# A change to a kernel

A Trainium2 kernel in Tile. Each change is traced through the code before it is run; then its result is given, and at the end why.

## The inputs

From the reference program:

~~~python
D_MODEL = 2048
BATCH = 1
SEQ = 512
DEPTH = 1
DEC_BATCH = 8
DEC_SEQ = 1
PAST_LEN = 2048
PAGE_SIZE = 128
N_META = 16
HEAD_DIM = 64
N_Q_HEADS = 16
N_KV_HEADS = 4
Q_PER_KV = N_Q_HEADS // N_KV_HEADS
ATTN_WIDTH = N_Q_HEADS * HEAD_DIM
KV_WIDTH = N_KV_HEADS * HEAD_DIM
WINDOW = 128
BLOCK = 128
ROPE_THETA = 10000.0
SSM_WIDTH = D_MODEL // 2
SSM_GROUP = 16
N_SSM_GROUPS = SSM_WIDTH // SSM_GROUP
SSM_STATE = 64
EPS = 1e-6
Q_END = ATTN_WIDTH
K_END = Q_END + KV_WIDTH
V_END = K_END + KV_WIDTH
ZA_END = V_END + ATTN_WIDTH
U_END = ZA_END + SSM_WIDTH
ZS_END = U_END + SSM_WIDTH
GA_END = ZS_END + D_MODEL
IN_WIDTH = GA_END + D_MODEL
IN_SPLITS = (Q_END, K_END, V_END, ZA_END, U_END, ZS_END, GA_END)
kernel_name = "hybrid_swa_sink_s5_meta_decode_step"
~~~

The reference program's inputs, by name, type and shape:

~~~text
x_prompt: float32 [1, 512, 2048]
x_sample: float32 [8, 1, 2048]
cache_win_k: float32 [1, 8, 128, 4, 64]
cache_win_v: float32 [1, 8, 128, 4, 64]
cache_meta_k: float32 [1, 8, 16, 4, 64]
cache_meta_v: float32 [1, 8, 16, 4, 64]
state_ssm_re: float32 [1, 8, 64, 64]
state_ssm_im: float32 [1, 8, 64, 64]
meta_tokens: float32 [16, 2048]
norm_gain: float32 [1, 2048]
w_in: float32 [1, 2048, 8704]
q_norm_gain: float32 [1, 64]
k_norm_gain: float32 [1, 64]
sinks: float32 [1, 16]
a_re: float32 [1, 64, 64]
a_im: float32 [1, 64, 64]
log_dt: float32 [1, 64]
b_re: float32 [1, 64, 64, 16]
b_im: float32 [1, 64, 64, 16]
c_re: float32 [1, 64, 16, 64]
c_im: float32 [1, 64, 16, 64]
d_skip: float32 [1, 1024]
w_glu: float32 [1, 1024, 1024]
b_glu: float32 [1, 1024]
w_attn_out: float32 [1, 1024, 2048]
w_ssm_out: float32 [1, 1024, 2048]
w_out: float32 [1, 2048, 2048]
~~~

## The kernel

This version passes the check below. Parts that the changes do not touch are left out, as marked.

~~~python
import math
from contextlib import ExitStack
import numpy as np
import concourse.bass as bass
import concourse.tile as tile
from concourse import mybir
F32 = mybir.dt.float32
F32R = mybir.dt.float32r
I32 = mybir.dt.int32
AF = mybir.ActivationFunctionType
ALU = mybir.AluOpType
AX = mybir.AxisListType
P = 128
L = 66
NB = 2
NC = 132
CH = 268
def bc(ap, axis, n):
    a = ap.unsqueeze(axis)
    s = list(a.shape)
    s[axis] = n
    return a.to_broadcast(s)
class OnPool:
    def __init__(self, nc, tmp):
        self.e, self.tmp = nc.gpsimd, tmp
    def __getattr__(self, name):
        return getattr(self.e, name)
    def scalar_tensor_tensor(self, out, in0, scalar, in1, op0, op1):
        n = int(np.prod(out.shape[1:]))
        t = self.tmp.tile([P] + list(out.shape[1:]), F32, name=f"st{n}")
        self.e.tensor_scalar(out=t, in0=in0, scalar1=scalar, scalar2=None, op0=op0)
        self.e.tensor_tensor(out=out, in0=t, in1=in1, op=op1)
def acc_exp(v, pool, out, x, n):
    c = pool.tile([P, n], F32, name="ex_c")
    k = pool.tile([P, n], F32, name="ex_k")
    r = pool.tile([P, n], F32, name="ex_r")
    q = pool.tile([P, n], F32, name="ex_q")
    ki = pool.tile([P, n], I32, name="ex_i")
# ... lines 39 to 51 left out
def cmul(v, pool, out, a, br, bi, sh, tag):
    n = int(np.prod(sh))
    pat = {1: "p (r a) -> p r a", 2: "p (r a b) -> p r a b"}[len(sh)]
    kw = dict(zip("ab", sh))
    t1 = pool.tile([P, 2 * n], F32, name=tag + "1").rearrange(pat, r=2, **kw)
    t2 = pool.tile([P, 2 * n], F32, name=tag + "2").rearrange(pat, r=2, **kw)
    v.tensor_tensor(out=t1, in0=a, in1=bc(br, 1, 2), op=ALU.mult)
    v.tensor_tensor(out=t2, in0=a, in1=bc(bi, 1, 2), op=ALU.mult)
    v.tensor_tensor(out=out[:, 0], in0=t1[:, 0], in1=t2[:, 1], op=ALU.subtract)
    v.tensor_tensor(out=out[:, 1], in0=t1[:, 1], in1=t2[:, 0], op=ALU.add)
KEPT = (("prm", (3, 32)), ("lam", (2, 32)), ("lamp", (2, 4, 32)), ("Fk", (8, 32)), ("nF", (2, 32)), ("r4", (32,)),
        ("T6", (2, 32, 6)), ("T11", (2, 32, 11)), ("car", (2, 32)))
NKEPT = sum(int(np.prod(s)) for _, s in KEPT)
def shaped(ap, sh):
    n = "abc"[:len(sh)]
    return ap if len(sh) == 1 else ap.rearrange(f"p ({' '.join(n)}) -> p {' '.join(n)}", **dict(zip(n, sh)))
class Places:
    def __init__(self, flats, spots):
        self.free, self.spots, self.at = [[f, 0] for f in flats], dict(spots), {}
    def take(self, n):
        for f in self.free:
            if f[1] + n <= f[0].shape[1]:
                f[1] += n
                return f[0][:, f[1] - n:f[1]]
        raise ValueError("no place")
    def tile(self, shape, dt, name=None):
        n = int(np.prod(shape[1:]))
        if name not in self.at:
            spot = self.spots.get(name)
            if spot:
                base, o = spot
                if base not in self.at:
                    self.at[base] = self.take(self.spots[base, "size"])
                self.at[name] = self.at[base][:, o:]
            else:
                self.at[name] = self.take(n)
        t = self.at[name][:, 0:n]
        return shaped(t if dt == F32 else t.bitcast(dt), shape[1:])
# ... lines 90 to 103 left out
def kept(ap):
    r, o = {}, 0
    for nm, sh in KEPT:
        n = int(np.prod(sh))
        r[nm] = shaped(ap[:, o:o + n], sh)
        o += n
    r["Fre"], r["nFre"], r["nFim"] = r["Fk"][:, 0], r["nF"][:, 0], r["nF"][:, 1]
    return r
def ssm_prep(nc, K, tmp, psum, dram, R, ident, a_prm, later):
# ... lines 113 to 116 left out
    m2 = tmp.tile([P, 32], F32, name="m2")
    t = tmp.tile([P, 32], F32, name="th")
# ... lines 119 to 126 left out
    dt = tmp.tile([P, 32], F32, name="dt")
    acc_exp(v, tmp, dt, ldt, 32)
    yield 3.0
    x = tmp.tile([P, 32], F32, name="xr")
    v.tensor_tensor(out=x, in0=are, in1=dt, op=ALU.mult)
    rho = tmp.tile([P, 32], F32, name="rho")
    acc_exp(v, tmp, rho, x, 32)
    th = tmp.tile([P, 32], F32, name="th")
# ... lines 135 to 137 left out
    n = tmp.tile([P, 2, 32], F32, name="sc_n")
    k = tmp.tile([P, 2, 32], F32, name="sc_k")
    r = tmp.tile([P, 2, 32], F32, name="sc_r")
    s = tmp.tile([P, 2, 32], F32, name="sc_s")
    q = tmp.tile([P, 2, 32], F32, name="sc_q")
# ... lines 143 to 164 left out
    e1 = tmp.tile([P, 2, 32], F32, name="e1")
# ... lines 166 to 169 left out
    g = tmp.tile([P, 2, 32], F32, name="f_g")
    v.tensor_scalar(out=g[:, 0], in0=lam[:, 0], scalar1=1.0, scalar2=None, op0=ALU.subtract)
    v.tensor_copy(out=g[:, 1], in_=lam[:, 1])
    naim = tmp.tile([P, 32], F32, name="f_n")
    v.tensor_scalar(out=naim, in0=aim, scalar1=-1.0, scalar2=None, op0=ALU.mult)
    Fq = tmp.tile([P, 2, 32], F32, name="f_q")
# ... lines 176 to 191 left out
    def norm(z, sh, tag):
        nn = int(np.prod(sh))
        a = tmp.tile([P, 2 * nn], F32, name=tag + "a").rearrange("p (r a) -> p r a", r=2)
        zz = z.rearrange("p r a b -> p r (a b)") if len(sh) == 2 else z
        v.tensor_tensor(out=a, in0=zz, in1=zz, op=ALU.mult)
        v.tensor_tensor(out=a[:, 0], in0=a[:, 0], in1=a[:, 1], op=ALU.add)
        v.tensor_scalar(out=a[:, 0], in0=a[:, 0], scalar1=-0.5, scalar2=1.5, op0=ALU.mult, op1=ALU.add)
        v.tensor_tensor(out=zz, in0=zz, in1=bc(a[:, 0], 1, 2), op=ALU.mult)
    def powers(tab, z, cnt, tag):
# ... lines 201 to 203 left out
        for i in range(3):
            nz = tmp.tile([P, 2, 32], F32, name=f"{tag}z{i}")
# ... lines 206 to 220 left out
    for n in ("z2", "z4"):
        nz = tmp.tile([P, 2, 32], F32, name=n)
# ... lines 223 to 225 left out
    Z = tmp.tile([P, 2, 32], F32, name="Z")
    cmul(v, tmp, Z, zs[2], zs[1][:, 0], zs[1][:, 1], (32,), "c32_")
    Zs = yield from powers(T11, Z, 11, "zb")
    c = tmp.tile([P, 2, 32], F32, name="zc")
    c2 = tmp.tile([P, 2, 32], F32, name="zc2")
# ... lines 231 to 238 left out
    ft = psum.tile([P, 512], F32, name="tr")
    fts = tmp.tile([P, 2, P], F32, name="fts")
    with later():
        for h in range(2):
            nc.tensor.transpose(out=ft[:, 128 * h:128 * h + 128], in_=Fk[:, 4 * h:4 * h + 4].rearrange("p k a -> p (k a)"),
                                identity=ident)
    yield 0.0
    yield None
    nc.scalar.copy(out=fts.rearrange("p h s -> p (h s)"), in_=ft[:, 0:256])
    FD = dram.tile([8, 32, P], F32, name="FD")
# ... lines 249 to 251 left out
def ssm_states(nc, cst, pool, R, a_h0):
    v = nc.vector
    A0, N0 = (cst.tile([P, 32, 2, 8], F32, name=n) for n in ("A0", "N0"))
    nc.sync.dma_start(out=A0, in_=a_h0)
    R["A0"], R["N0"] = A0, N0
    R["sst"] = cst.tile([P, 32, 2, 8], F32, name="sst")
    R["pst"] = cst.tile([P, 32, 2], F32, name="pst")
# ... lines 259 to 262 left out
    t1, t2 = (pool.tile([P, 2, 512], F32, name=n, bufs=1)[:, 0].rearrange("p (a r s) -> p a r s", a=32, r=2) for n in ("rt1", "rt2"))
# ... lines 264 to 269 left out
def ssm_consts(nc, pool, dram, R, D, ub, a_bT, a_bN, a_cT, e32, d_skip, later, free):
    v = nc.vector
    ps = slice(4 * ub, 4 * ub + 4)
    f4 = pool.tile([P, 2, 512], F32, name="f4", bufs=1)
    for j in range(4):
        row = R["FD"][3 - j::4, ps, :].rearrange("i a s -> i (a s)").unsqueeze(0).to_broadcast([32, 2, 512])
        nc.sync.dma_start(out=f4[32 * j:32 * j + 32], in_=row)
    bN = pool.tile([P, 4, 2, 32], F32, name="bN", bufs=1)
    nc.sync.dma_start(out=bN, in_=a_bN[:, ps])
    c = pool.tile([P, 4, 2, 32], F32, name="c", bufs=1)
# ... lines 280 to 282 left out
    t1 = pool.tile([P, 4, 2, 4, 32], F32, name="ct1", bufs=1)
    t2 = pool.tile([P, 4, 2, 4, 32], F32, name="ct2", bufs=1)
    s1 = pool.tile([P, 4, 2, 32], F32, name="s1", bufs=1)
    s2 = pool.tile([P, 4, 2, 32], F32, name="s2", bufs=1)
    bb = pool.tile([P, 4, 2, 32], F32, name="bb", bufs=1)
    def times(dst, src, x):
        nc.scalar.activation(out=dst, in_=src, func=AF.Copy, scale=x)
# ... lines 290 to 296 left out
    for r, t in ((0, t1), (1, t2)):
        for k in range(4):
            for a in range(4):
                times(t[:, a, :, k], c[:, a], R["lamp"][:, r, k, 4 * ub + a:4 * ub + a + 1])
            if k % 2:
                yield 0.0
                yield None
    while not free():
        yield None
    B = pool.tile([P, 2, 512], F32, name="B")
    nc.sync.dma_start(out=B, in_=a_bT[ub])
    CL = pool.tile([P, 4, 2, 5, 32], F32, name="CL")
    nc.scalar.copy(out=CL[:, :, :, 0], in_=c)
    yield 0.0
    yield None
    r1 = pool.tile([P, 2, 512], F32, name="rt1", bufs=1)
    r2 = pool.tile([P, 2, 512], F32, name="rt2", bufs=1)
# ... lines 314 to 321 left out
    yield 0.6
    v.tensor_tensor(out=CL[:, :, 0, 1:5], in0=t1[:, :, 0], in1=t2[:, :, 1], op=ALU.subtract)
    v.tensor_tensor(out=CL[:, :, 1, 1:5], in0=t1[:, :, 1], in1=t2[:, :, 0], op=ALU.add)
    D["CL"] = CL
    yield 1.4
    yield None
    kp = R["kp"]
    with later():
        for a in range(4):
            for i in range(2):
                nc.tensor.matmul(kp[32 * a:32 * a + 32, 0:P], lhsT=bb[:, a, i], rhs=CL[:, a, i, 0:4],
# ... lines 333 to 335 left out
    k0 = pool.tile([P, P], F32, name="k0", bufs=1)
    nc.scalar.copy(out=k0[:, 32:P], in_=kp[:, 32:P])
    v.scalar_tensor_tensor(out=k0[:, 0:32], in0=e32, scalar=d_skip[:, ub:ub + 1], in1=kp[:, 0:32], op0=ALU.mult, op1=ALU.add)
    kD = dram.tile([P, P], F32, name="kD4", bufs=2)
# ... lines 340 to 343 left out
    tab = pool.tile([P, 2, 4, L], F32, name="tab")
    x = R["T11"][:, :, ps]
    y = R["T6"][:, :, ps]
    t1 = pool.tile([P, 4, 11, 6], F32, name="rt1", bufs=1)
    t2 = pool.tile([P, 4, 11, 6], F32, name="rt2", bufs=1)
    tv = tab.rearrange("p r a (i j) -> p r a i j", j=6)
    def outer(dst, i, j):
        v.tensor_tensor(out=dst, in0=bc(x[:, i], 3, 6), in1=bc(y[:, j], 2, 11), op=ALU.mult)
# ... lines 352 to 366 left out
def ssm_load(nc, U, uD):
    src = uD.rearrange("(a q) c -> q a c", a=4)
    for r in range(4):
        s, c = divmod(r, 2)
        rows, o = U[32 * r:32 * r + 32], c * CH
        nc.gpsimd.dma_start(out=rows[:, :, 12:8 + NC], in_=src[:, :, o + 8 + 128 * s:o + 136 + 128 * s])
        nc.gpsimd.dma_start(out=rows[:, :, 8:12], in_=src[:, :, o + 4 * s:o + 4 * s + 4])
    for rows, k in ((U[0:32], 0), (U[96:128], 8 + NC)):
        for c in range(2):
            nc.gpsimd.dma_start(out=rows[:, :, k + 4 * c:k + 4 * c + 4], in_=src[:, :, c * CH + 264:c * CH + CH])
def ssm_block(nc, pool, R, D, ub, y_out, later):
    v = nc.vector
    U, T = R["U"][ub % 2], R["T"][ub % 2]
    w = pool.tile([P, NB, 4, 2, L], F32, name="w", bufs=1)
    H = R["H"]
# ... lines 382 to 384 left out
    tab = D["tab"]
    bu = R["bu"]
    def place(h, i, e):
        if (h, i) == (1, 0):
            return bu[2][:, 140 * e:140 * e + 140]
        return bu[e][:, 280:420] if h else bu[i][:, 140 * e:140 * e + 140]
    with later():
        for h in range(2):
            for e in range(2):
                for i in range(2):
                    nc.tensor.matmul(place(h, i, e), lhsT=D["B"][:, i, 2 * h + e], rhs=U[:, 2 * h + e, 8:16 + NC],
                                     start=True, stop=True)
    yield 0.0
    yield None
    for h in range(2):
        p1 = pool.tile([P, 2, 2, NB, L], F32, name="p1", tag="rt1", bufs=1)
        p2 = pool.tile([P, 2, 2, NB, L], F32, name="p2", tag="rt2", bufs=1)
        for i in range(2):
            parts = [(slice(0, 2), bu[2 if h else i][:, 0:280].rearrange("p (e c) -> p e c", e=2))]
            if (h, i) == (1, 1):
                parts = [(slice(e, e + 1), place(1, 1, e).unsqueeze(1)) for e in range(2)]
# ... lines 406 to 417 left out
    for n in range(NB):
        if n:
            g = w[:, n - 1, :, :, L - 1]
            k1 = pool.tile([P, 4, 2], F32, name="k1", bufs=1)
            k2 = pool.tile([P, 4, 2], F32, name="k2", bufs=1)
# ... lines 423 to 431 left out
    for n in range(NB):
        t1 = pool.tile([P, 4, 2, L], F32, name="rt1", bufs=1)
        t2 = pool.tile([P, 4, 2, L], F32, name="rt2", bufs=1)
# ... lines 435 to 443 left out
    with later():
        for e in range(2):
            o = [bu[n][:, 140 * e:140 * e + 140] for n in range(2)]
            for n in range(2):
                nc.tensor.matmul(o[n], lhsT=T[:, 2 * e + n], rhs=U[:, 2 * e + n, 0:140], start=True, stop=False)
            for n in range(2):
                for i in range(2):
                    nc.tensor.matmul(o[n], lhsT=D["CL"][:, 2 * e + n, i, 1:5], rhs=H[:, 2 * e + n, i, 0:140], start=False,
                                     stop=(i == 1))
    yield 0.0
    yield None
    ga = pool.tile([P, 4, 140], F32, name="g", bufs=1)
    o = [(ga[:, n::2], bu[n][:, 0:280].rearrange("p (e c) -> p e c", e=2)) for n in range(2)]
    for g, b in o:
        nc.scalar.activation(out=g, in_=b, func=AF.Square, scale=math.sqrt(0.044715))
# ... lines 459 to 473 left out
NEG = -1.0e30
def rsqrt_dve(nc, pool, out, v_, shape, tag, end="t", iters=3):
    v = nc.vector
    t = pool.tile(shape, F32, name=tag + end)
    oi, vi = out.bitcast(I32), v_.bitcast(I32)
    v.tensor_scalar(out=oi, in0=vi, scalar1=1, scalar2=None, op0=ALU.arith_shift_right)
    v.tensor_scalar(out=oi, in0=oi, scalar1=-1.0, scalar2=1597463007.0, op0=ALU.mult, op1=ALU.add)
    for _ in range(iters):
        v.tensor_tensor(out=t, in0=v_, in1=out, op=ALU.mult)
        v.scalar_tensor_tensor(out=t, in0=t, scalar=-0.5, in1=out, op0=ALU.mult, op1=ALU.mult)
        v.scalar_tensor_tensor(out=out, in0=t, scalar=1.5, in1=out, op0=ALU.add, op1=ALU.mult)
def sample_heads(nc, pool, dram, smc, idn, raw, rk, rq, ps, later):
    v = nc.vector
    all_ = pool.tile([P, 576], F32, name="x12", tag="cache")
    x, sw, rb, qs, kvs = (all_[:, a:a + 8 * n].rearrange("p (n s) -> p n s", s=8)
                          for a, n in ((0, 12), (96, 12), (192, 12), (288, 8), (352, 4)))
    for c in range(2):
        cols = slice(4 * c, 4 * c + 4)
        src, swap = (raw[:, k, :, c, 264:268].rearrange("n p j -> p n j") for k in range(2))
        nc.gpsimd.dma_start(out=x[:, :, cols], in_=src)
        for bl in (slice(0, 2), slice(4, 12)):
            nc.gpsimd.dma_start(out=sw[:, bl, cols], in_=swap[:, bl])
        for e in range(2):
            half = slice(64 * e, 64 * e + 64)
            for dst, r, w in ((rb[half, 4:12, cols], rq, 260), (rb[half, 0:2, cols], rk, CH)):
                s = r[e::2, c * w + w - 4:c * w + w]
                nc.gpsimd.dma_start(out=dst, in_=s.unsqueeze(0).to_broadcast([64] + list(s.shape)))
        yield 0.0
    for _ in range(6):
# ... lines 503 to 520 left out
    qD = dram.tile([8, 8, P], F32, name="qD")
    kD = dram.tile([2, 8, 2, P], F32, name="kD")
# ... lines 523 to 528 left out
def sample_weigh(nc, pool, dram, qD, kD, a_sink, a_kc, a_vc, later):
    v = nc.vector
    qv, vn = (pool.tile([P, 64], F32, name=n, bufs=1) for n in ("qv", "vn"))
    sk = pool.tile([P, 1], F32, name="sk", bufs=1)
# ... lines 533 to 536 left out
    NK, CK = 144, 9
    s = pool.tile([P, NK], F32, name="ssc", bufs=1)
    new = kD[0].rearrange("s b (e d) -> (s b e) d", e=2)
    def load_k(c):
        t = pool.tile([P, CK, 64], F32, name="cache")
        n = CK if c < 15 else CK - 1
        nc.gpsimd.dma_start(out=t[:, 0:n], in_=a_kc[:, c * CK:c * CK + n])
        if n < CK:
            for r in range(4):
                nc.gpsimd.dma_start(out=t[r::4, n], in_=new)
        return t
    def load_v(c):
        t = pool.tile([P, 4, NK - 1], F32, name="cache")
        nc.gpsimd.dma_start(out=t, in_=a_vc[:, 4 * c:4 * c + 4])
        return t
    def weighed(load, by, n, out):
        more = load(0)
        yield 0.0
        yield None
        yield None
        for c in range(16):
            t, more = more, load(c + 1) if c < 15 else None
            v.tensor_tensor(out=t, in0=t, in1=by, op=ALU.mult)
            v.tensor_reduce(out=out[:, c * n:(c + 1) * n], in_=t, axis=AX.X, op=ALU.add)
            yield 1.5
            for _ in range(CWAIT):
                yield None
    yield from weighed(load_k, bc(qv, 1, CK), CK, s)
    m = pool.tile([P, 4], F32, name="m", bufs=1)
# ... lines 566 to 575 left out
    o = pool.tile([P, 64], F32, name="o_s", tag="qv", bufs=1)
# ... lines 577 to 579 left out
    oD = dram.tile([P, 64], F32, name="oD")
# ... lines 581 to 583 left out
class Attn:
    def __init__(self, nc, pool, psum, dram, C, oT, gates, raw, rk, rq, later):
        self.nc, self.pool, self.psum, self.dram, self.C, self.oT = nc, pool, psum, dram, C, oT
        self.KH = [pool.tile([P, 4, 144], F32R, name=f"KH{i}", bufs=1) for i in range(4)]
        self.KL = [pool.tile([P, 4, 144], F32R, name=f"KL{i}", bufs=1) for i in range(4)]
        self.VV = pool.tile([P, 4, 256], F32, name="V", bufs=1)
        self.V = [self.VV[:, i] for i in range(4)]
        self.Vm = pool.tile([P, 256], F32, name="Vm", bufs=1)
        self.pm = pool.tile([P, 4, P], F32, name="pm", bufs=1)
        for t in (self.Vm, self.pm):
            nc.gpsimd.memset(t[64:128], 0.0)
        self.raw, self.rk, self.rq, self.gates = raw, rk, rq, gates
        self.QT, self.D = {}, {}
        self.held, self.later = None, later
    def load(self, i, W, row):
        nc, pool = self.nc, self.pool
        cs = slice(CH - W, CH)
        t = pool.tile([P, 2, 2, W], F32, name="sbw")
        for k in range(2):
            nc.sync.dma_start(out=t[:, k], in_=self.raw[i][k][:, :, cs])
        sb, sw = t[:, 0], t[:, 1]
        rb = pool.tile([P, 2 * W], F32, name="rb")
        for e in range(2):
            nc.sync.dma_start(out=rb[64 * e:64 * e + 64], in_=row(e).unsqueeze(0).to_broadcast([64, 2 * W]))
        return sb, sw, rb
    def load_q(self, kv):
        self.pre = [self.load(4 + n, 260, lambda h: self.rq[2 * n + h]) for n in (2 * kv, 2 * kv + 1)]
# ... lines 611 to 629 left out
    def keys(self, k_out):
# ... lines 631 to 633 left out
        for e in range(2):
            sb = yield from self.rope(rows[e], CH, self.C["kg"], self.C["kgs"])
            nc.sync.dma_start(out=k_out[e], in_=sb)
            for h in range(2):
                kv, own = 2 * e + h, slice(64 * h, 64 * h + 64)
                M = bc(sb[own, :, 0:8], 1, 4)
                def tm(t, part):
                    a = t[part]
                    b = a[:, :, 16:144].rearrange("p b (c s i) -> p c b s i", c=2, s=2)
                    return (b[:, 0], b[:, 1], a[:, :, 0:16].rearrange("p b (c i) -> p b c i", c=2))
                T = [sb[own, c, 8:264].rearrange("p (s b i) -> p b s i", s=2, b=4) for c in range(2)]
                KH, KL = self.KH[kv], self.KL[kv]
# ... lines 646 to 653 left out
    def values(self, e):
        nc, pool = self.nc, self.pool
        sb = pool.tile([P, 2, CH], F32, name="sv")
        nc.sync.dma_start(out=sb, in_=self.raw[2 + e][0])
        yield None
        vb = pool.tile([P, 4, P], F32, name="vb", tag=("po", "pp")[e], bufs=1)
# ... lines 660 to 662 left out
        mt = pool.tile([P, 4, 2, 8], F32, name="mt", bufs=1)
# ... lines 664 to 666 left out
        with self.later():
            ps, pm = (self.psum.tile([P, 512], F32, name=n) for n in ("tr", "wg"))
# ... lines 669 to 675 left out
    def queries(self, kv):
        nc, v = self.nc, self.nc.vector
        for j in range(2):
            sb = yield from self.rope(self.pre[j], 260, self.C["qg"], self.C["qgs"], True)
            for h in range(2):
                q = self.pool.tile([P, 4, P], F32R, name=f"QT{2 * j + h}", bufs=1)
# ... lines 682 to 688 left out
    def scores(self, kv, b):
        nc, pool, v, C = self.nc, self.pool, self.nc.vector, self.C
        KH = self.KH[kv].rearrange("p b k -> p (b k)")
        KL = self.KL[kv].rearrange("p b k -> p (b k)")
        k0 = 144 * (b - 1) + 16 if b else 0
        S = pool.tile([P, 4, 145], F32, name="S")
        nc.gpsimd.tensor_copy(out=S[:, :, 144], in_=C["sink"][:, 4 * kv:4 * kv + 4])
        for j in range(2):
            ps = self.psum.tile([P, 2, 512], F32, name="aux")
# ... lines 698 to 707 left out
    def softmax(self, kv, S):
        nc, pool, v, C = self.nc, self.pool, self.nc.vector, self.C
        m = pool.tile([P, 4], F32, name="m")
        v.tensor_reduce(out=m, in_=S, axis=AX.X, op=ALU.max)
        v.tensor_scalar(out=m, in0=m, scalar1=-0.125, scalar2=None, op0=ALU.mult)
        den = pool.tile([P, 4], F32, name="den")
# ... lines 714 to 717 left out
        Pn = pool.tile([P, 4, P], F32, name="Pn", bufs=1)
        Pm = pool.tile([P, 4, 16], F32, name="Pm", bufs=1)
# ... lines 720 to 723 left out
    def turn(self, kv, b, Pn, Pm):
        nc, pool, v, C = self.nc, self.pool, self.nc.vector, self.C
        ps, pv = (self.psum.tile([P, 512], F32, name=n) for n in ("tr", "wg"))
# ... lines 727 to 729 left out
        po = pool.tile([P, 4, P], F32, name="po", bufs=1)
# ... lines 731 to 735 left out
        if b:
            pp = pool.tile([P, 4, P], F32, name="pp", bufs=1)
# ... lines 738 to 740 left out
    def weigh(self, kv, b, pv, parts):
        nc = self.nc
        for i, (V, pr) in enumerate(parts):
            for e in range(2):
                nc.tensor.matmul(pv[64 * e:64 * e + 64, 0:256], lhsT=V, rhs=pr[:, e::2],
                                 start=(i == 0), stop=(i == len(parts) - 1))
        for x in range(2):
            o, g = (t[:, :, 0:256].rearrange("p c (s b i) -> p b c s i", s=2, b=4)[:, b]
                    for t in (self.oT[:, 2 * kv + x], self.zr[:, x]))
            nc.vector.tensor_tensor(out=o, in0=pv[:, 128 * x:128 * x + 128].rearrange("p (c s i) -> p c s i", c=2, s=2),
                                    in1=g, op=ALU.mult)
    def gate(self, kv):
        self.zr = self.pool.tile([P, 2, 2, 260], F32, name="zr", bufs=1)
        self.nc.sync.dma_start(out=self.zr.rearrange("p x c w -> p x (c w)"),
                               in_=self.gates[2 * kv:2 * kv + 2].rearrange("x p w -> p x w"))
    def blocks(self, kv, last):
        for b in range(4):
            yield None
            if b == 1 and not last:
                self.load_q(kv + 1)
            with self.later():
                S = self.scores(kv, b)
# ... lines 763 to 771 left out
            if b == 0:
                while not self.gated(kv):
                    yield None
                self.gate(kv)
                ks = slice(64 * kv, 64 * kv + 64)
                dv = self.pool.tile([P, 3, 64], F32, name="dV", bufs=1)
# ... lines 778 to 789 left out
    def sample(self, oD):
        nc, pool, v = self.nc, self.pool, self.nc.vector
        o = pool.tile([P, 2, 64], F32, name="o_s", tag="sv")
        for n in range(2):
            nc.gpsimd.dma_start(out=o[:, n], in_=oD)
        zs = pool.tile([P, 8, 2, 4], F32, name="zs", tag="dV", bufs=1)
        for c in range(2):
            nc.gpsimd.dma_start(out=zs[:, :, c], in_=self.gates[:, :, 260 * c + 256:260 * c + 260].rearrange("b p w -> p b w"))
        yield None
        yield None
        yield None
        ps = self.psum.tile([P, 2, 512], F32, name="aux")
        with self.later():
            nc.tensor.transpose(out=ps[:, 0, 0:128], in_=o.rearrange("p a d -> p (a d)"), identity=self.C["idn"])
        for e in range(2):
            part = slice(64 * e, 64 * e + 64)
# ... lines 806 to 810 left out
NUNIT = 176
CWAIT = 1
GRAIN = 2
BUDGET = 6.4
GBUDGET = 0.4
BUDGET2, BUDGET3, BUDGET4 = 6.0, 3.4, 4.8
HIGH = 4000
NLOAD = 3
NDELAY = 1
ATTC = (("kg", 1), ("kgs", 1), ("qg", 1), ("qgs", 1), ("mown", P), ("mprev", P), ("bd64", 4), ("sink", 16))
NXR = 10
NWARM = 9
NA, NQ = 4, 15
XORDER = (list(range(16, 25)) + list(range(16)) + list(range(32, 16 + 2 * NQ)) + list(range(25, 32))
# ... lines 825 to 829 left out
class Background:
    def __init__(self, tc, lanes=3):
        self.tc, self.after = tc, ()
        self.lanes = [[] for _ in range(lanes)]
        self.credit, self.fair, self.cap = 0.0, True, 3.0
    def add(self, gen, lane=0):
        self.lanes[lane].append(gen)
    def step(self, budget):
        self.credit = min(self.credit, self.cap) + budget
        ways = list(self.lanes)
        while any(ways) and self.credit > 0:
            for q in ways if self.fair else ways[:1]:
                if not q or self.credit <= 0:
                    continue
                try:
# ... lines 845 to 851 left out
                if cost is None:
                    ways = [w for w in ways if w is not q]
                    break
                self.credit -= cost
            ways = [w for w in ways if w]
    def drain(self):
        while any(self.lanes):
            self.step(1e6)
        self.credit = 0.0
class Stream:
    def __init__(self, tc, nc, pool, w, ahead=2):
        self.tc, self.nc, self.pool, self.w, self.ahead = tc, nc, pool, w, ahead
        self.made, self.i, self.parts, self.limit = 0, 0, {}, NUNIT
    def tiles(self, i, pool=None):
        raw = (pool or self.pool).tile([P, 8, P], F32, name="raw", bufs=3)
        hi = (pool or self.pool).tile([P, 8, P], F32R, name="whi", bufs=3)
        lo = (pool or self.pool).tile([P, 8, P], F32R, name="wlo", bufs=3)
        self.parts[i] = (hi, lo)
        return raw, hi, lo
    def piece(self, i, t, ks):
        nc = self.nc
        raw, hi, lo = (a[:, ks] for a in t)
        nc.sync.dma_start(out=raw, in_=self.w[i][:, ks])
        nc.scalar.copy(out=hi, in_=raw)
        self.dve = nc.vector.tensor_tensor(out=lo, in0=raw, in1=hi.bitcast(F32), op=ALU.subtract).ins
    def make(self, i):
        with self.tc.high_priority(offset=HIGH):
            self.piece(i, self.tiles(i), slice(0, 8))
    def fill(self, n):
        while self.made < min(self.limit, self.i + n):
            self.make(self.made)
            self.made += 1
    def get(self, ahead=None):
        self.fill(1 + (self.ahead if ahead is None else ahead))
        self.i += 1
        return self.parts.pop(self.i - 1)
class Quads:
    LOADS = (0, 1, 2, None, 3, None, None)
    SUMS = ((), (), ((1, 2),), ((1, 0), (2, 0)), ((1, 3),), (), ())
    SRC = (0, 1, 1, 1, 1, 3, 2)
    def __init__(self, tc, nc, w, first, n, pool, more_raw, more_parts):
        self.tc, self.nc, self.w, self.first, self.n, self.pool = tc, nc, w, first, n, pool
        self.more, self.fourth, self.mr, self.mp = None, None, more_raw, more_parts
        self.loaded, self.made, self.i = 0, 0, 0
        self.raw, self.parts = {}, {}
    def load(self, upto):
        while self.loaded < min(upto, 4 * self.n):
            k = self.loaded
            pool, bufs = (self.pool, 3) if k % (3 + self.mr) < 3 else (self.more, self.mr)
            if k == 3 and self.fourth:
                pool, bufs = self.fourth, 1
            if pool is None:
                return
            t = pool.tile([P, 8, P], F32, name="raw", bufs=bufs)
            with self.tc.high_priority(offset=HIGH):
                self.nc.sync.dma_start(out=t, in_=self.w[self.first + k])
            self.raw[k] = t
            self.loaded += 1
    def make(self, r):
        nc = self.nc
        q, s = divmod(r, 7)
        if self.LOADS[s] is not None:
            self.load(4 * q + self.LOADS[s] + 4)
        if r < 7 and self.fourth:
            s = (0, 1, 2, 5, 3, 4, 6)[s]
        t = self.raw[4 * q + self.SRC[s]]
        pool, bufs = (self.pool, 3) if r % (3 + self.mp) < 3 else (self.more, self.mp)
        hi = pool.tile([P, 8, P], F32R, name="whi", bufs=bufs)
        lo = pool.tile([P, 8, P], F32R, name="wlo", bufs=bufs)
        with self.tc.high_priority(offset=HIGH):
            for oi in self.SUMS[s]:
                if r < 7 and self.fourth and oi == (2, 0):
                    nc.gpsimd.dma_start(out=self.raw[2], in_=self.w[self.first], accum_op=ALU.add)
                    continue
                o, i = (self.raw[4 * q + j] for j in oi)
                nc.vector.tensor_tensor(out=o, in0=o, in1=i, op=ALU.add)
            nc.scalar.copy(out=hi, in_=t)
            nc.vector.tensor_tensor(out=lo, in0=t, in1=hi.bitcast(F32), op=ALU.subtract)
        self.parts[r] = hi, lo
    def upto(self, n):
        while self.made < min(7 * self.n, n):
            self.make(self.made)
            self.made += 1
    def get(self, ahead=3):
        self.upto(self.i + 1 + ahead)
        self.i += 1
        return self.parts.pop(self.i - 1)
def trunk(tc, A, O):
    nc = tc.nc
    v = nc.vector
    PS, DR = bass.MemoryType.PSUM, bass.MemoryType.DRAM
    st = ExitStack()
    ent = st.enter_context
    cst = ent(tc.tile_pool(name="cst", bufs=1))
    wp = ent(tc.tile_pool(name="wp", bufs=2))
    ev = ent(tc.tile_pool(name="ev", bufs=2))
    dram = ent(tc.tile_pool(name="dram", bufs=1, space=DR))
    auxc, mmc = (tc.tile_pool(name=n, bufs=b, space=PS) for n, b in (("auxp", 1), ("mmp", 2)))
# ... lines 950 to 953 left out
    def const(name, pool=cst, dt=F32, bufs=None):
        t = pool.tile(list(A[name].shape), dt, name="k_" + name, bufs=bufs)
        nc.sync.dma_start(out=t, in_=A[name])
        return t
    R_ = cst.tile([P, 2, CH], F32, name="R")
    at = att = oT = orp = None
    gD = dram.tile([48, P, 520], F32, name="gD")
    yD = dram.tile([8, P, 520], F32, name="yD")
    warm = cst.tile([P, 1], F32, name="warm")
    nc.gpsimd.memset(warm, 0.0)
    nc.scalar.activation(out=warm, in_=warm, func=AF.Tanh)
    xn = tc.tile_pool(name="xn", bufs=1)
    xp = xn.__enter__()
    xh, xl = (xp.tile([P, 8, 3, CH], F32R, name=n) for n in ("xh", "xl"))
    quarter = {}
    def quarters():
        for t, n in ((xh, "xhq"), (xl, "xlq")):
            quarter[id(t)] = xp.tile([P, 8, CH], F32R, name=n)
    quarters()
    def xk(t, kt, c, w0):
        if (kt % 2, c) == (0, 1):
            return quarter[id(t)][:, kt // 2, w0:CH]
        return t[:, kt // 2, (0, 1 + c)[kt % 2], w0:CH]
    def xkeep(kt, src, c):
        g = gain[:, kt:kt + 1]
        if c is None and kt % 2:
            dst = [(t[:, kt // 2, 1:3] for t in (xh, xl))]
            src = [src]
# ... lines 982 to 993 left out
    def mm(n, hi_of, lo_of, w0, budget=None, after=None, pool=None, name=None):
        ps = pool.tile([P, 2, 512], F32, name=name) if pool else mmp.tile([P, 2, 512], F32, name="mm")
        W = CH - w0
        for h in range(n):
            wh, wl = ws.get()
            for k in range(8):
                kt = 8 * h + k
                first, last = kt == 0, kt == 8 * n - 1
                for (wt, xo, f, l) in ((wh, hi_of, first, False), (wh, lo_of, False, False), (wl, hi_of, False, last)):
                    for c in range(2):
                        m = nc.tensor.matmul(ps[:, c, 0:W], lhsT=wt[:, k], rhs=xo(kt, c), start=f, stop=l)
                if k % grain[0] == grain[0] - 1:
                    bg.last = m.ins
                    bg.after = (ws.dve,) if at is not None else ()
                    bg.step((bud[0] if budget is None else budget) * grain[0] / 8)
            while pend and h == 0:
                pend.pop(0)()
            if after:
                after(h)
        return ps[:, :, 0:W]
    def mm_x(w0, **kw):
        return mm(2, lambda k, c: xk(xh, k, c, w0), lambda k, c: xk(xl, k, c, w0), w0, **kw)
    def flat(t):
        return t.rearrange("p c w -> p (c w)")
    def halves(t):
        return t.rearrange("p (c w) -> p c w", c=2)
    nx = 0
    def xblock(**kw):
        nonlocal nx
        i, nx = XORDER[nx], nx + 1
        ps = mm_x(8, **kw)
        with tc.high_priority(offset=HIGH):
            evac(i, ps)
    def evac(i, ps, z=None):
        z = z or ev.tile([P, 2, 260], F32, name="z")
        v.tensor_tensor(out=z, in0=ps, in1=R_[:, :, 8:CH], op=ALU.mult)
        if not 16 <= i < 32:
            nc.scalar.activation(out=z, in_=z, func=AF.Tanh, scale=0.5)
        else:
            t = ev.tile([P, 2, 260], F32, name="t")
            nc.scalar.activation(out=t, in_=z, func=AF.Tanh, scale=0.5)
            v.scalar_tensor_tensor(out=z, in0=t, scalar=1.0, in1=z, op0=ALU.add, op1=ALU.mult)
        nc.sync.dma_start(out=gD[i], in_=flat(z))
    with tc.tile_pool(name="xld", bufs=2, side="right") as xld:
        ones = xld.tile([P, P], F32, name="ones", bufs=1)
        v.memset(ones, 1.0)
        wt = aux.tile([P, 512], F32, name="tr")
        for _ in range(NWARM):
            nc.tensor.matmul(wt[:, 0:P], lhsT=ones, rhs=ones, start=True, stop=True)
        acc = xld.tile([P, 2, CH], F32, name="acc", bufs=1)
        def square(kt):
            sq = acc if kt == 0 else xld.tile([P, 2, CH], F32, name="xsq")
            nc.scalar.activation(out=sq, in_=xrs[kt], func=AF.Square)
            if kt:
                v.tensor_tensor(out=acc, in0=acc, in1=sq, op=ALU.add)
        def keep(i, ps):
            t = xld.tile([P, 2, CH], F32, name="xr", bufs=NXR)
            with tc.high_priority(offset=HIGH):
                nc.scalar.copy(out=t[:, :, 0:260], in_=ps)
            early.append((i, t[:, :, 0:260]))
        xrs, early = [], []
        NB0 = 3
        ps3 = [aux.tile([P, 2, 512], F32, name="aux")] + [mmp.tile([P, 2, 512], F32, name="mm") for _ in range(2)]
        gain = cst.tile([P, 16], F32, name="gain")
        pieces = {0: 1, 1: 1, 2: 2, 4: 4, 8: 4, 12: 4}
        for kt in range(16):
            xr = xld.tile([P, 2, CH], F32, name="xr", bufs=NXR)
# ... lines 1061 to 1064 left out
            if kt % 8 == 0:
                first = ws.made
                w3 = [ws.tiles(first + j) if kt == 0 else ws.tiles(first + j, xld) for j in range(NB0)]
                ws.made = ws.i = first + NB0
            kp = xkeep(kt, xr, None)
            next(kp)
            for j in range(NB0):
                if kt in pieces:
                    ws.piece(first + j, w3[j], slice(kt % 8, kt % 8 + pieces[kt]))
            next(kp)
            for (_, wh, wl), ps in zip(w3, ps3):
                for (wt, xo, f, l) in ((wh, xh, kt == 0, False), (wh, xl, False, False), (wl, xh, False, kt == 15)):
                    for c in range(2):
                        nc.tensor.matmul(ps[:, c, 0:260], lhsT=wt[:, kt % 8], rhs=xk(xo, kt, c, 8), start=f, stop=l)
            if kt > 1:
                square(kt - 2)
# ... lines 1081 to 1087 left out
        rp = [aux.tile([P, 512], F32, name=n) for n in ("tr", "wg")]
        toks = [(i, 128 * i, min(128, 2 * CH - 128 * i)) for i in range(5)]
        var = xld.tile([P, 5], F32, name="var", bufs=1)
        rt = xld.tile([P, 5], F32, name="rt", bufs=1)
        v.memset(var, 1.0)
        for i, t0, n in toks:
            nc.tensor.matmul(rp[1][0:n, 32 + i:33 + i], lhsT=af[:, t0:t0 + n], rhs=ones[:, 0:1], start=True, stop=True)
        for sl, n in ((slice(0, 4), P), (slice(4, 5), 24)):
            v.tensor_scalar(out=var[0:n, sl], in0=rp[1][0:n, 32 + sl.start:32 + sl.stop], scalar1=1.0 / 2048, scalar2=1e-6,
# ... lines 1097 to 1099 left out
        for i, t0, n in toks:
            dg = xld.tile([P, P], F32, name="dg")
            v.tensor_scalar(out=dg[0:n, 0:n], in0=idn[0:n, 0:n], scalar1=rt[0:n, i:i + 1], scalar2=None, op0=ALU.mult)
            nc.tensor.matmul(rp[i // 4][:, t0 % 512:t0 % 512 + n], lhsT=ones[0:n], rhs=dg[0:n, 0:n], start=True, stop=True)
        v.tensor_copy(out=Rf[:, 0:512], in_=rp[0])
        v.tensor_copy(out=Rf[:, 512:536], in_=rp[1][:, 0:24])
# ... lines 1106 to 1110 left out
    C = {"idn": idn}
# ... lines 1112 to 1114 left out
    def ssm_sets():
        nonlocal ready
        for ub in range(8):
            Ds[ub] = {}
            yield from ssm_consts(nc, sp, dram, S, Ds[ub], ub, A["bT"], A["bN"], A["cT"], e32, dsk,
                                  lambda: tc.issue_after(bg.last), lambda: ub - 2 not in Ds)
            ready = ub
    def load_u():
        for ub in sorted(uDs):
            if ub < done + 2:
                ssm_load(nc, S["U"][ub % 2], uDs.pop(ub))
    def ssm(ub):
        nonlocal done
        while ready < ub:
            yield None
        yield from ssm_block(nc, sp, S, Ds[ub], ub, yD[ub], lambda: tc.issue_after(bg.last))
        del Ds[ub]
        done = ub + 1
        load_u()
    rawD = dram.tile([12, 2, P, 2, CH], F32, name="rawD")
    skD, rkD = (dram.tile([4, 2 * CH], F32, name=n) for n in ("skD", "rkD"))
    sqD, rqD = (dram.tile([16, 520], F32, name=n) for n in ("sqD", "rqD"))
    C["sel"] = const("sel")
    sqs = []
    def heads(i):
        W = CH if i < 4 else 260
        ps = mm_x(CH - W)
        sb = ev.tile([P, 2, W], F32, name="z")
# ... lines 1143 to 1151 left out
        sq = ev.tile([P, 2, W], F32, name="t")
        nc.scalar.activation(out=sq, in_=sb, func=AF.Square)
        sqs.append(sq)
        def sums():
            if "ax" not in S:
                S["ax"] = aux.tile([P, 2, 512], F32, name="aux")
# ... lines 1158 to 1163 left out
            ss = ev.tile([P, W], F32, name="z")
# ... lines 1165 to 1171 left out
    def head_norms():
        for src, dst, p, n in ((skD, rkD, 67, 32), (sqD, rqD, P, 65)):
            r1 = ev.tile([p, n], F32, name="z")
            r2 = ev.tile([p, n], F32, name="z")
            flat2 = lambda t: t.rearrange("a b -> (a b)").rearrange("(p n) -> p n", n=n)
            nc.sync.dma_start(out=r1, in_=flat2(src))
            v.tensor_scalar(out=r1, in0=r1, scalar1=1.0 / 64, scalar2=1e-6, op0=ALU.mult, op1=ALU.add)
            rsqrt_dve(nc, ev, r2, r1, [p, n], "t", "")
            nc.sync.dma_start(out=flat2(dst), in_=r2)
    smp = []
    def samples():
        qk = yield from sample_heads(nc, smpl, dram, smc, C["idn"], rawD, rkD, rqD, S["ax"][:, 1, P:],
                                     lambda: tc.issue_after(bg.last))
        smp.extend(qk)
        smp.extend((yield from sample_weigh(nc, smpl, dram, *qk, A["ssk"], A["kc"], A["vc"], lambda: tc.issue_after(bg.last))))
    def product(bank, W, x, first, ps=range(8)):
        for p in ps:
            for (wt, e, f, l) in ((W[0], 0, True, False), (W[0], 1, False, False), (W[1], 0, False, True)):
                m = nc.tensor.matmul(bank, lhsT=wt[:, p], rhs=x(p, e), start=first and f and p == 0,
                                     stop=l and p == 7, skip_group_check=not first and len(ps) == 8)
        bg.last = m.ins
    def quad(qs, x, banks, y, done, late=False, step=lambda: None, last=None):
        a, b, c, d = banks
        first = ((b, 0), (d, 6), (c, 3), (b, 4))
        kept = (y[0][:, 0], 1.0), (y[1][:, 0], 1.0), (y[1][:, 1], -1.0)
        def keep3(n):
            with tc.high_priority(offset=HIGH):
                nc.scalar.activation(out=kept[n][0], in_=first[n][0], func=AF.Copy, scale=kept[n][1])
        W = [qs.get() for n in range(4)] if late else []
# ... lines 1201 to 1207 left out
        for n, (bank, k) in enumerate(first):
# ... lines 1209 to 1237 left out
    tauc = tc.tile_pool(name="tau", bufs=1, side="right")
    tau = tauc.__enter__()
    tbc = tc.tile_pool(name="tb", bufs=1, side="right")
    tb = tbc.__enter__()
    tt = [tau.tile([P, 2, 4, 260], F32R, name=f"tau{p}") for p in range(8)]
    def taus():
        xgs = []
        def load(p):
            if p < 8:
                xgs.append(tb.tile([P, 2, 2, CH], F32, name="xg", bufs=4))
                with tc.issue_after(bg.last):
                    nc.sync.dma_start(out=xgs[p], in_=A["x"][:, 2 * p:2 * p + 2])
# ... lines 1250 to 1252 left out
        for p in range(8):
# ... lines 1254 to 1257 left out
            T = tb.tile([P, 4, 260], F32, name="T", bufs=2)
# ... lines 1259 to 1269 left out
    for i in range(NA):
        if i == NA - 1:
            bg.drain()
            tbc.__exit__(None, None, None)
            qrc = tc.tile_pool(name="qr", bufs=1, side="right")
# ... lines 1275 to 1280 left out
    prc = tc.tile_pool(name="prf", bufs=1, space=PS)
    prp = prc.__enter__()
    def xpart(k, c):
        return lambda p, e: xk((xh, xl)[e], 2 * p + k, c, 8)
    xs = [xpart(0, 0), xpart(1, 0), xpart(1, 1)] + [lambda p, e, n=n: tt[p][:, e, n] for n in range(4)]
    S = {}
    flats = [xp.tile([P, 8 * CH], F32, name="work", tag=n) for n in ("xhq", "xlq")]
    bg.add(ssm_prep(nc, kept(flats[0][:, 0:NKEPT]), Places([flats[1], flats[0][:, NKEPT:]], spots()), aux, dram, S, C["idn"],
                    A["prm"], lambda: tc.issue_after(bg.last)))
    kD = dram.tile([P, NKEPT], F32, name="kept")
    def again():
        nc.gpsimd.dma_start(out=kD, in_=flats[0][:, 0:NKEPT])
        quarters()
        raw = [qs.more.tile([P, 8, P], F32, name="raw", bufs=3).rearrange("p k n -> p (k n)") for _ in range(3)]
        raw = [raw[n // 3][:, CH * (n % 3):CH * (n % 3) + CH] for n in range(8)]
        for n, r in enumerate(raw):
            nc.sync.dma_start(out=r, in_=A["x"][:, 2 * n, 1])
        yield 0.0
        yield None
        for n, r in enumerate(raw):
            list(xkeep(2 * n, r, 1))
            yield 0.5
    for q in range(NQ):
        if q == NQ - 1:
            bg.drain()
        y = [ev.tile([P, 2, 260], F32, name="zt"[q % 2]) for n in range(2)]
        banks = {k: prp.tile([P, 512], F32, name=f"pr{(q + n) % 4}")[:, 0:260] for n, k in enumerate("bdca")}
        if q == 0:
            banks["b"] = aux.tile([P, 2, 512], F32, name="aux")[:, 0, 0:260]
        i0, nx, nst = nx, nx + 2, 0
        def step():
            nonlocal nst
            nst += 1
            if (q, nst) == (NQ - 1, 3):
                bg.add(again())
            bg.step(GBUDGET if q < NQ - 1 else 1.2)
            if q == NQ - 1:
                if nst == 1:
                    ws.i = ws.made = qs.first + 4 * NQ
                    ws.limit = NUNIT
                if nst > 4:
                    ws.fill(nst - 4)
        quad(qs, xs, [banks[k] for k in "abcd"], y, lambda n: evac(XORDER[i0 + n], y[n], y[n]), step=step)
    prc.__exit__(None, None, None)
    mmc = tc.tile_pool(name="mmp", bufs=2, space=PS)
# ... lines 1326 to 1329 left out
    smplc = tc.tile_pool(name="smpl", bufs=2)
    smpl = smplc.__enter__()
    scst = tc.tile_pool(name="scst", bufs=1, side="right")
    sc = scst.__enter__()
    kt_ = sc.tile([P, NKEPT], F32, name="kept")
    nc.sync.dma_start(out=kt_, in_=kD)
    S.update(kept(kt_))
    for n_, (kind, n) in enumerate(ORDER1):
# ... lines 1338 to 1346 left out
        if sp is None:
            spool = tc.tile_pool(name="ssm", bufs=2, side="right")
            sp = spool.__enter__()
            S["T"] = [sp.tile([P, 4, P], F32, name="T") for _ in range(2)]
            S["U"] = [sp.tile([P, 4, 16 + NC], F32, name="U") for _ in range(2)]
# ... lines 1352 to 1355 left out
            S["H"] = sp.tile([P, 4, 2, 9 + NC], F32, name="H", bufs=1)
            S["d0"] = [sp.tile([P, 8, L], F32, name="d0") for _ in range(2)]
            for t in (S["H"][:, :, :, 8], *(d[:, :, 0] for d in S["d0"])):
                nc.gpsimd.memset(t, 0.0)
            S["ax"] = S.get("ax") or aux.tile([P, 2, 512], F32, name="aux")
            S["bu"] = [aux.tile([P, 512], F32, name=n) for n in ("tr", "wg")] + [S["ax"][:, 0]]
# ... lines 1362 to 1366 left out
        uf = sp.tile([P, 2, CH], F32, name="uf", bufs=1)
        with tc.high_priority(offset=HIGH):
            v.tensor_tensor(out=uf, in0=ps, in1=R_, op=ALU.mult)
        uD = dram.tile([P, 2 * CH], F32, name="uD", bufs=8)
# ... lines 1371 to 1374 left out
    def attention():
# ... lines 1376 to 1382 left out
        orp = ent(tc.tile_pool(name="orp", bufs=1, side="right"))
        oT = orp.tile([P, 8, 2, 260], F32, name="oT")
        att = tc.tile_pool(name="att", bufs=2, side="right")
# ... lines 1386 to 1395 left out
        C["neg"] = ap.tile([P, 1], F32, name="neg", bufs=1)
        nc.gpsimd.memset(C["neg"], NEG)
        at = Attn(nc, ap, aux, dram, C, oT, gD[24:32], rawD, rkD, rqD, lambda: tc.issue_after(bg.last))
# ... lines 1399 to 1406 left out
        at.gated = lambda kv: max(XORDER.index(24 + 2 * kv + n) for n in range(2)) < nx
# ... lines 1408 to 1428 left out
    def part(ts):
        return lambda k, c: ts[k][:, 260 * c:260 * c + 260]
    def pieces(t, n):
        return [t[:, i] for i in range(n)]
    def in_place(name, tags):
        return sum((pieces(xp.tile([P, n, 520], F32R, name=name + t[2:], tag=t), n) for t, n in zip(tags, (12, 4))), [])
    def split(src, hi, lo):
        nc.scalar.copy(out=hi, in_=src)
        v.tensor_tensor(out=lo, in0=src, in1=hi.bitcast(F32), op=ALU.subtract)
    def attended():
# ... lines 1439 to 1444 left out
        late = tc.tile_pool(name="late", bufs=1, side="right")
        a2 = late.__enter__().tile([P, 16, 520], F32R, name="A2")
# ... lines 1447 to 1454 left out
    ps = mmp.tile([P, 2, 512], F32, name="mm")
# ... lines 1456 to 1475 left out
    for b in range(8):
        yr = ev.tile([P, 520], F32, name="t")
        zr = ev.tile([P, 520], F32, name="z")
# ... lines 1479 to 1482 left out
        with tc.high_priority(offset=HIGH):
            t = ev.tile([P, 2, 260], F32, name="t")
# ... lines 1485 to 1488 left out
    sD = dram.tile([16, P, 520], F32, name="sD")
    for i in range(16):
        gs = ev.tile([P, 2, 260], F32, name="t")
        nc.sync.dma_start(out=flat(gs), in_=gD[i])
        ps = mm(1, part(Y2), part(Y2[8:]), 8)
        with tc.high_priority(offset=HIGH):
            z = ev.tile([P, 2, 260], F32, name="z")
# ... lines 1496 to 1501 left out
    cbp = ent(tc.tile_pool(name="cbp", bufs=1))
    cb = []
    qs = Quads(tc, nc, A["w"], NUNIT, 8, wp, 4, 2)
    qs.fourth = ent(tc.tile_pool(name="fourth", bufs=1))
    for i in range(16):
        p = i // 2
        ga = ev.tile([P, 2, 260], F32, name="t")
        nc.sync.dma_start(out=flat(ga), in_=gD[32 + i])
        sd = ev.tile([P, 2, 260], F32, name="z")
        nc.sync.dma_start(out=flat(sd), in_=sD[i])
        if i % 2 == 0:
            T0 = cbp.tile([P, 4, 260], F32, name="T0")
# ... lines 1514 to 1518 left out
        with tc.high_priority(offset=HIGH):
# ... lines 1520 to 1523 left out
            c = (cbp if p else orp).tile([P, 2, 7, 260], F32R, name=f"cb{p}", tag=f"cb{p}" if p else "oT")
            cb.append(c)
            nc.scalar.copy(out=c[:, 0, 0:3], in_=T0[:, 0:3])
            T1 = cbp.tile([P, 4, 260], F32, name="T1")
# ... lines 1528 to 1534 left out
    qs.more = ent(tc.tile_pool(name="rwp", bufs=1, side="right"))
    mmc.__exit__(None, None, None)
    prc = tc.tile_pool(name="prp", bufs=1, space=PS)
    prp = prc.__enter__()
    for j in range(0, 16, 2):
        xr, y = [], []
        for n in range(2):
            xr.append(ev.tile([P, 2, 260], F32, name="t"))
            nc.sync.dma_start(out=xr[n], in_=A["x"][:, j + n, :, 8:CH])
            y.append(ev.tile([P, 2, 260], F32, name="z"))
        banks = {k: prp.tile([P, 512], F32, name=f"pr{(j // 2 + n) % 4}")[:, 0:260] for n, k in enumerate("bdca")}
        if j == 0:
            banks["b"] = aux.tile([P, 2, 512], F32, name="aux")[:, 0, 0:260]
        def done(n):
            v.scalar_tensor_tensor(out=y[n], in0=y[n], scalar=1.0 / 16, in1=xr[n], op0=ALU.mult, op1=ALU.add)
            nc.sync.dma_start(out=O["y"][j + n], in_=flat(y[n]))
        def ready():
            v.scalar_tensor_tensor(out=y[1], in0=y[1], scalar=1.0 / 16, in1=xr[1], op0=ALU.mult, op1=ALU.add)
        def finish(b):
            for c in range(2):
                v.scalar_tensor_tensor(out=y[1][:, c], in0=b, scalar=-1.0 / 16, in1=y[1][:, c], op0=ALU.mult, op1=ALU.add)
                nc.sync.dma_start(out=O["y"][j + 1][:, 260 * c:260 * c + 260], in_=y[1][:, c])
# ... lines 1557 to 1561 left out
def _cols():
    import numpy as np
    halves = []
    for c in range(2):
        t = [np.arange(2 * s + c, 528, 4) for s in range(2)]
        halves += [t[0][:4], t[1][:4], t[0][4:], t[1][4:], np.arange(528 + 4 * c, 532 + 4 * c)]
    return np.concatenate(halves)
# ... lines 1569 to 1586 left out
def _layout(i):
# ... lines 1588 to 1591 left out
    X = np.concatenate([i["meta_tokens"], i["x_prompt"][0], i["x_sample"][:, 0]])
    h["x"] = cc(X[_cols()].T.reshape(16, P, 2, CH).transpose(1, 0, 2, 3))
    h["gain"] = cc(i["norm_gain"][0].reshape(16, P).T)
    def units(w, a, b):
        w = w[:, a:b]
        nk, nb = w.shape[0] // 1024, w.shape[1] // P
        return w.reshape(nk, 8, P, nb, P).transpose(3, 0, 2, 1, 4).reshape(nb * nk, P, 1024)
# ... lines 1599 to 1602 left out
    def quads(m):
        n = m.shape[1] // 256
        m = m.reshape(8, 2, P, n, 2, P).transpose(3, 4, 1, 2, 0, 5)
        return np.stack([m[:, 0, 0], m[:, 1, 1], m[:, 1, 0], m[:, 0, 1]], 1).reshape(4 * n, P, 1024)
# ... lines 1607 to 1630 left out
    h["ssk"] = cc(np.tile(i["sinks"][0], 8)[:, None])
# ... lines 1632 to 1636 left out
    def st(a):
        return a[0].reshape(32, 2, 64).transpose(1, 2, 0).reshape(P, 32)
# ... lines 1639 to 1655 left out
_OUTS = {"y": (16, P, 520), "k": (2, P, 2, CH), "v": (2, P, 2, CH), "pst": (P, 32, 2), "sst": (P, 32, 2, 8),
# ... lines 1657 to 1676 left out
def kernel(**inputs):
# ... lines 1678 to 1681 left out
    A, O = {}, {}
    for k, a in arrays.items():
        A[k] = nc.dram_tensor("in_" + k, a.shape, mybir.dt.from_np(a.dtype), kind="ExternalInput").ap()
    for k, s in _OUTS.items():
        O[k] = nc.dram_tensor("out_" + k, s, F32, kind="ExternalOutput").ap()
# ... lines 1687 to 1691 left out
~~~

## The check

Each version is built for the chip and then run in the instruction-level simulator with its race detector on. The run must end, and the outputs must be finite and agree with the reference within bounds. A version can fail by a data race, a semaphore race, a deadlock, NaN or inf, wrong values, a read of memory that it has not written, or a refusal by the build. The simulator fills memory that was never written with NaN and refuses most reads of bytes that still belong to an earlier tile. Tile gives a tile its slot at its first write; tiles of one tag take their slots in the order in which the code first writes them, while other ready work may be reordered; a deadlock over slots is found when the kernel is built.

## Change 1, to the kernel above

~~~diff
--- before.py
+++ after.py
@@ -329,6 +329,13 @@
     with later():
         for a in range(4):
             for i in range(2):
+                for q in range(2):
+                    nc.tensor.matmul(R["bu"][i][64*(1-q):64*(1-q) + 64, 128*a:128*a+70], lhsT=CL[64*q:64*q+64, a, 0, 0:2],
+                       rhs=CL[64*q:64*q+64, a, i, 0:4].rearrange("p a b -> p (a b)")[:, 0:70],
+                                 start=True, stop=True)
+                    nc.tensor.matmul(R["bu"][1-i][64*(q):64*(q) + 64, 128*a:128*a+70], lhsT=CL[64*q:64*q+64, a, 0, 0:2],
+                       rhs=CL[64*q:64*q+64, a, i, 0:4].rearrange("p a b -> p (a b)")[:, 0:70],
+                                 start=True, stop=True)
                 nc.tensor.matmul(kp[32 * a:32 * a + 32, 0:P], lhsT=bb[:, a, i], rhs=CL[:, a, i, 0:4],
                                  start=(i == 0), stop=(i == 1))
     yield 0.0
~~~

### Trace

1. There is one hunk, in `ssm_consts`, inside the existing `with later():` loop over `a` and `i`. Before each `kp` matmul it adds a `q` loop with two matmuls. They read `CL[64*q:64*q+64, ...]` from SBUF and write `R["bu"][i]` and `R["bu"][1-i]`, columns `128*a` to `128*a+69`, on partition halves `64*(1-q)` and `64*q`. There is no new tile, tag or semaphore. Total added: 4 x 2 x 2 x 2 = 32 matmuls.

2. Are shapes and bounds legal? `CL` is `[P, 4, 2, 5, 32]`. The stationary `CL[.., a, 0, 0:2]` is 64 partitions by 2 x 32 = 64 columns, so M = 64. The moving `CL[.., a, i, 0:4]` flattens to 128 contiguous elements, cut to 70. The output is 64 partitions by 70. At a=0 the columns are 0..69, at a=2 they are 256..325, and at a=3 384..453, below 512. Starts at 0 and 64 are permitted tile positions. Closed.

3. Is `CL` written before it is read? Plane 0 comes from `nc.scalar.copy(out=CL[:, :, :, 0], in_=c)`, and planes 1:5 from the two `v.tensor_tensor(out=CL[:, :, r, 1:5]...)`. All precede `D["CL"] = CL`, and Tile adds the waits. No unwritten read there.

4. Does `R["bu"]` exist? `ssm_sets` passes `S` as `R`, and `S["bu"] = [aux.tile([P, 512], F32, name=n) for n in ("tr", "wg")] + [S["ax"][:, 0]]` is built in the block that also makes `sp`. So `bu[0]` and `bu[1]` are two distinct single-bank PSUM tiles. The line that queues `ssm_sets` is left out; it needs `sp`, which the same block opens.

5. Which array tile does each new matmul use? Trip a=0, i=0:
 - M1 (q=0): rows 0-63, `bu[0]`, partitions 64-127.
 - M2 (q=0): rows 0-63, `bu[1]`, partitions 0-63.
 - M3 (q=1): rows 64-127, `bu[0]`, partitions 0-63.
 - M4 (q=1): rows 64-127, `bu[1]`, partitions 64-127.
 Then the `kp` matmul uses all 128 rows with column tile 32*0.
 Trip a=0, i=1 swaps banks: M1' rows 0-63 to `bu[1]` 64-127; M2' to `bu[0]` 0-63; M3' rows 64-127 to `bu[1]` 0-63; M4' to `bu[0]` 64-127. A middle trip (a=2) and the last (a=3, i=1) repeat this with other columns.

6. Can M1 and M3 be in flight together? Both write `bu[0]`, from different row tiles, with only M2 between them. M1 occupies array rows 0-63 and columns 64-127, M2 rows 0-63 and columns 0-63, M3 rows 64-127 and columns 0-63: no sub-array is shared. The Trainium skill (TensorE) says matmuls on distinct tiles run concurrently, about 4 ns apart, though they start and end in program order. No semaphore comes between, since Tile gives two TensorE instructions queue order only.

7. Do the disjoint partition halves close it? The Trainium skill (PSUM) quotes that different column tiles may share a bank on disjoint partitions, but different row tiles may not access the same bank at once, and software must order them. The measured collision is per bank and quadrant, so M1 against M3 alone is forbidden by the quoted rule without being the measured case. M2 against M4 has the same shape on `bu[1]`.

8. Is there a same-quadrant pair too? M4 (rows 64-127) and M1' (rows 0-63) both write `bu[1]`, partitions 64-127, columns 0-69. Between them stands only the `kp` matmul. At a=0 it uses array columns 0-31, which M4 does not occupy, and it brings no completion wait. Likewise M3 to M2' on `bu[0]` 0-63; there `kp` shares columns with M3. Nothing printed orders M4 before M1' by completion.

9. Does the content of `bu` matter? `ssm` polls `while ready < ub: yield None`, so `ssm_sets` must run in another lane. `ssm_block` writes `bu`, then does `yield 0.0` and `yield None` before reading it. `free` holds set `ub` until block `ub-2` is done, so its new matmuls fall during block `ub-1`. With `start=True` they overwrite live columns such as 0:140, giving finite wrong values if they land in that window. The exact turn depends on left-out yields, so this is possible rather than certain.

10. Ranking: the unordered row-tile writes into one bank occur on every schedule, from the first call at a=0, before any output is compared. The overwrite of `bu` comes second. The forecast is a PSUM bank conflict reported as a data race, with wrong values as the alternative if the detector admits disjoint quadrants and takes `kp` as a separator.

Verdict before the run: it fails with a data race (chance of passing: 9 in 100).

### Result

The version failed with a data race.

~~~text
PsumBankConflict: PSUM bank conflict (core 0): PE WRITE(wg_5293) and the earlier PE WRITE(wg_5293) both use PSUM bank 3, partitions 64-95, and nothing orders them: the earlier instruction is PE instruction #3637 and engine PE is only synchronized with PE instructions through #3597. PSUM collision: two Tensor Engine matmuls from different row tiles (stationary operands at SBUF partitions 64 and 0, tiling mode 64x64) write the same PSUM bank quadrant (partitions 64-127 and 64-127) without ordering. The PE array runs different row tiles of one tiling mode concurrently; on trn2 this is NRT error 1004 (PSUM_COLLISION) at 4 or more fp32 columns per matmul and silently wrong sums at 1-2 columns.
Prior Instruction I-5550 :  PE Matmult out=[dt.float32@wg_5293_set+32768:[[512, 64], [1, 70]]] in=[dt.float32@CL_5476_set+81920:[[1280, 64], [1, 70]], dt.float32@CL_5476_set+81920:[[1280, 64], [1, 64]]] start_tensor_calc=True stop_tensor_calc=True tile_size=(64, 64) tile_position=(64, 64) 
Current Instruction I-5552 :  PE Matmult wait:S[DVE_49]>=418 out=[dt.float32@wg_5293_set+32768:[[512, 64], [1, 70]]] in=[dt.float32@CL_5476_set+160:[[1280, 64], [1, 70]], dt.float32@CL_5476_set:[[1280, 64], [1, 64]]] start_tensor_calc=True stop_tensor_calc=True tile_size=(64, 64) tile_position=(0, 64) 
~~~

## Trying a fix

Step 8 found it: M4, I-5550 at tile (64, 64), against M1', I-5552 at (0, 64), both on `wg_5293`, partitions 64-127. Giving each row tile its own bank keeps them apart, so `bu[q]`; columns 420:490 also avoid step 9's overwrite, since `place` ends at 420.

~~~diff
--- before.py
+++ after.py
@@ -331,8 +331,8 @@
             for i in range(2):
                 for q in range(2):
-                    nc.tensor.matmul(R["bu"][i][64*(1-q):64*(1-q) + 64, 128*a:128*a+70], lhsT=CL[64*q:64*q+64, a, 0, 0:2],
+                    nc.tensor.matmul(R["bu"][q][64*(1-q):64*(1-q) + 64, 420:490], lhsT=CL[64*q:64*q+64, a, 0, 0:2],
                        rhs=CL[64*q:64*q+64, a, i, 0:4].rearrange("p a b -> p (a b)")[:, 0:70],
                                  start=True, stop=True)
-                    nc.tensor.matmul(R["bu"][1-i][64*(q):64*(q) + 64, 128*a:128*a+70], lhsT=CL[64*q:64*q+64, a, 0, 0:2],
+                    nc.tensor.matmul(R["bu"][q][64*(q):64*(q) + 64, 420:490], lhsT=CL[64*q:64*q+64, a, 0, 0:2],
                        rhs=CL[64*q:64*q+64, a, i, 0:4].rearrange("p a b -> p (a b)")[:, 0:70],
                                  start=True, stop=True)
~~~

Rows 0-63 now write only `bu[0]` and rows 64-127 only `bu[1]`, on every trip, so no bank sees two row tiles of the 64x64 mode. All 32 matmuls stay. Columns 420:490 lie inside 512 and outside the printed uses of `bu`. `start=True` still clears written-bits over the bank, but the printed accumulation groups hold no yield. Left-out users of these columns, and 128-row matmuls next to 64-row ones, are the remaining risk; a pass is likely. Chance of passing: 85 in 100.

The patched version passed the check.

The run confirms that one bank per row tile ends the conflict; the patched version was not run on a chip. The patch cures the fault and keeps all 32 matmuls. It gives up the bank swap over `i` and the column spread over `a`. Moving to 420:490 was not tested alone, so it does not prove step 9's overwrite real, and that no left-out line uses these columns is a guess. The added matmuls also run inside each `kp` group, between its `i = 0` and `i = 1` matmuls, which the remark on yields does not cover; the line that sets `R["kp"]` is left out, so that `kp` lies outside the banks of `bu[0]` and `bu[1]` is inferred from the pass. No other printed place needs mending.

## Why change 1 failed

The rule that decides is in the message and on the Trainium skill's PSUM page: different row tiles of one tiling mode must not write one bank quadrant unordered. Tile gives two TensorE accesses queue order only. Before the change, the printed matmuls into `bu` took all 128 rows, so no second row tile met them. Whether a chip would be harmed is open: the page measured error 1004 at 4 or more columns, and these have 70, but not with a `kp` matmul of another shape between.

The trace in hindsight. Step 8 decided it.

Step 9 is false where it says "`free` holds set `ub` until block `ub-2` is done, so its new matmuls fall during block `ub-1`". For `ub` 0 and 1, `ub - 2 not in Ds` holds at once. For later sets the printed lines place the matmuls after block `ub-2` and, through `while ready < ub`, before block `ub`, but not necessarily while block `ub-1` is running.

The result settles two doubts of step 10. The detector let M1/M3 and M2/M4 in disjoint quadrants go by, though they come earlier in the code, and it did not take `kp` as a separator. The quoted rule in step 7 is stricter than the check; the patched version keeps to it as well.

The overwrite of `bu` in step 9 rested on left-out yields and was never seen in a run; the patched version writes columns that no printed line reads. Step 4 also leaned on a left-out line.

To carry over. When matmuls that use only part of the array's rows are added, list tiling mode, row tile, bank and quadrant for each across consecutive loop trips, and look for two different row tiles of one tiling mode writing one bank quadrant with only queue order between them.
